# A change to a kernel

A Trainium2 kernel in raw Bass. Each change is traced through the code before it is run; then its result is given, and at the end why.

## The inputs

From the reference program:

~~~python
D_MODEL = 1024
BATCH = 1
SEQ = 1024
DEPTH = 1
MIX_WIDTH = D_MODEL
SGU_WIDTH = MIX_WIDTH // 2
SGU_GROUPS = 8
SGU_GROUP_DIM = SGU_WIDTH // SGU_GROUPS
CHUNK = 128
DIFF_WIDTH = MIX_WIDTH - SGU_WIDTH
DIFF_HEADS = 4
DIFF_HEAD_DIM = DIFF_WIDTH // (2 * DIFF_HEADS)
DIFF_V_DIM = 2 * DIFF_HEAD_DIM
Q_BLOCK = 128
REL_BUCKETS = 32
REL_MAX_DIST = 128
PEER_HEADS = 8
PEER_N_KEYS = 128
PEER_EXPERTS = PEER_N_KEYS * PEER_N_KEYS
PEER_TOPK = 16
PEER_KEY_DIM = 256
PEER_HALF = PEER_KEY_DIM // 2
PEER_TOKEN_BLOCK = 128
IN_COLS = 2 * SGU_WIDTH + 3 * DIFF_WIDTH
N_ADA = 6
EPS = 1e-6
kernel_name = "hybrid_sgu_diffattn_peer_block"
_drawn_inputs = setup_inputs
def setup_inputs(seed: int = 0) -> dict:
    key = jax.random.key(seed)
    ks = jax.random.split(key, 20)
    f32 = jnp.float32
    D = D_MODEL
    nrm = lambda k, shape, s: jax.random.normal(k, shape, f32) * s
    return {
        "x": nrm(ks[0], (BATCH, SEQ, D), 1.0),
        "c": nrm(ks[1], (BATCH, D), 1.0),
        "w_ada": nrm(ks[2], (DEPTH, D, N_ADA * D), 0.5 * D ** -0.5),
        "b_ada": nrm(ks[3], (DEPTH, N_ADA * D), 0.01),
        "norm_g": 1.0 + nrm(ks[4], (DEPTH, 4, D), 0.05),
        "w_in": nrm(ks[5], (DEPTH, D, IN_COLS), D ** -0.5),
        "sgu_ln_g": 1.0 + nrm(ks[6], (DEPTH, SGU_WIDTH), 0.05),
        "sgu_ln_b": nrm(ks[7], (DEPTH, SGU_WIDTH), 0.01),
        "sgu_w": nrm(ks[8], (DEPTH, SGU_GROUPS, CHUNK, CHUNK), CHUNK ** -0.5),
        "sgu_b": 1.0 + nrm(ks[9], (DEPTH, SGU_GROUPS, CHUNK), 0.1),
        "diff_lambda": nrm(ks[10], (DEPTH, 4, DIFF_HEAD_DIM), 0.1),
        "diff_subln_g": 1.0 + nrm(ks[11], (DEPTH, DIFF_V_DIM), 0.05),
        "rel_bias": nrm(ks[12], (REL_BUCKETS, DIFF_HEADS), 0.5),
        "w_out": nrm(ks[13], (DEPTH, MIX_WIDTH, D), MIX_WIDTH ** -0.5),
        "peer_w_query": nrm(ks[14], (DEPTH, D, PEER_HEADS * PEER_KEY_DIM), D ** -0.5),
        "peer_sub_keys": nrm(ks[15], (DEPTH, PEER_HEADS, 2, PEER_N_KEYS, PEER_HALF), PEER_HALF ** -0.5),
        "peer_u": nrm(ks[16], (DEPTH, PEER_EXPERTS, D), D ** -0.5),
        "peer_v": nrm(ks[17], (DEPTH, PEER_EXPERTS, D), D ** -0.5),
    }
def setup_inputs(seed=0):
    import zlib
    import numpy as np
    out = dict(_drawn_inputs(seed))
    spreads = {}
    factors = {'sgu_ln_b': 5.417}
    for name, (base, spread) in spreads.items():
        noise = np.random.default_rng([zlib.crc32(name.encode()), seed]).standard_normal(out[name].shape)
        drawn = base * np.exp(spread * noise) if base else spread * noise
        out[name] = __import__('jax').numpy.asarray(drawn.astype(out[name].dtype))
    for name, factor in factors.items():
        out[name] = (out[name] * factor).astype(out[name].dtype)
    return out
~~~

## The kernel

This version passes the check below. Parts that the changes do not touch are left out, as marked.

~~~python
import math
import concourse.bass as bass
from concourse import mybir
from contextlib import ExitStack
import numpy as np
F32 = mybir.dt.float32
F32R = mybir.dt.float32r
U32 = mybir.dt.uint32
I32 = mybir.dt.int32
ALU = mybir.AluOpType
ACT = mybir.ActivationFunctionType
AX = mybir.AxisListType
P = 128
D = 1024
DC = D // P
S = 1024
TT = S // P
HALF = 512
HEADS = 8
TOPK = 16
NKEY = 128
HC = 2 * HEADS
ETILES = NKEY
# ... lines 24 to 28 left out
NG = 3
# ... lines 30 to 33 left out
NBUF = 4
PICKS = HEADS * TOPK
# ... lines 36 to 39 left out
class Rows:
    STEPS = 2 * NG * PICKS
    U_STEPS = NG * PICKS
    def __init__(self, nc, ctx, h_rows, u_rows, v_rows):
# ... lines 44 to 46 left out
        self.buf = sb("fetched", [P, NBUF, D])
# ... lines 48 to 51 left out
        self.fetched = [sem(f"fetched{i}") for i in range(NBUF)]
        self.consumed, self.gelu_done, self.coef_done = sem("row_consumed"), sem("row_gelu"), sem("row_coef")
# ... lines 54 to 56 left out
    def fetch(self, pool, nc, n):
        table, tile, k = self.step(n)
        if table == 0 and k % TOPK == 0:
            pool.wait_ge(self.index_ready[tile], k // TOPK + 1)
        if n >= NBUF:
            pool.wait_ge(self.consumed, n - NBUF + 1)
        rows = (self.u_rows, self.v_rows)[table]
        nc.gpsimd.indirect_dma_start(self.buf[:, n % NBUF], None, rows,
                                     bass.IndirectOffsetOnAxis(ap=self.at[:, tile, k:k + 1], axis=0)).then_inc(self.fetched[n % NBUF], 16)
# ... lines 66 to 68 left out
    def use(self, dve, nc, n, total=None):
# ... lines 70 to 74 left out
        dve.wait_ge(self.fetched[n % NBUF], 16 * (n // NBUF + 1))
        if n:
            dve.wait_ge(self.consumed, n)
        row, pick = self.buf[:, n % NBUF], self.act[:, tile, k:k + 1]
# ... lines 79 to 86 left out
def row_schedule():
    per_slot = [2] * 16 + [2, 3] * 32 + [4] * 16 + [4, 3] * 16
    done, steps, gelu_at = HEAD_STEPS * HEADS, [], None
    for e, want in enumerate(per_slot):
        if done < Rows.U_STEPS:
            want = min(want, Rows.U_STEPS - done)
# ... lines 93 to 112 left out
def route_and_up(nc, h_hi, h_lo, stage, columns, ident, cols, keys_t, v_cols, v_in, a_in, g_raw, g_in, scores, act_d, gate_d, rows):
    with ExitStack() as ctx:
# ... lines 115 to 122 left out
        g_buf = sb("g_buf", [P, ETILES, GBLK])
# ... lines 124 to 164 left out
        last_n = NQ + ETILES - 1
        steps, in_up, gelu_at = row_schedule()
# ... lines 167 to 171 left out
        def _(sp):
# ... lines 173 to 196 left out
            for e in range(ETILES):
# ... lines 198 to 210 left out
            sp.wait_ge(lo_done, NQ + ETILES)
            for b in range(2):
                sp.dma_start(stage[:, (2 + b) * D:(3 + b) * D], v_cols[b]).then_inc(v_in[b], 16)
            for b in range(2):
                sp.wait_ge(res_out[b], 16 * ETILES // 2)
# ... lines 216 to 218 left out
        def _(act):
# ... lines 220 to 266 left out
            for e in range(ETILES):
# ... lines 268 to 270 left out
                if e == 2:
                    act.wait_ge(tile_routed, 1)
                    nc.scalar.activation(rows.gate[:], rows.gate[:], ACT.Exp).then_inc(exp_done, 1)
# ... lines 274 to 277 left out
                if e == gelu_at:
                    rows.gelu(act, nc)
# ... lines 280 to 363 left out
        def _(pool):
# ... lines 365 to 367 left out
            for n in range(in_up + NBUF):
                rows.fetch(pool, nc, n)
        @block.vector
        def _(dve):
            ch = Chain(dve, dve_step)
            def lo(n):
                dve.wait_ge(hi_done, n + 1)
                nc.vector.tensor_tensor(c_lo[:, n % 2], raw[:, n % 2], c_hi[:, n % 2].bitcast(F32), ALU.subtract).then_inc(lo_done, 1)
            def route(sc, idx_out, shifted_out):
# ... lines 377 to 407 left out
                ch.done(nc.vector.tensor_scalar(shifted_out, best[:], best[:, 0:1], None, ALU.subtract))
# ... lines 409 to 423 left out
            def row_head(tile, u):
                at = slice(u * TOPK, u * TOPK + TOPK)
                head = route([sc_out[:, c, tile] for c in range(2)], idx[:, :, at], rows.gate[:, tile, at])
                next(head)
                next(head)
                nc.vector.scalar_tensor_tensor(out=rows.at[:, tile, at], in0=idx[:, 1, at], scalar=float(NKEY), in1=idx[:, 0, at],
                                               op0=ALU.mult, op1=ALU.add).then_inc(rows.index_ready[tile], 1)
                dve.wait_ge(rows.index_ready[tile], u + 1)
            for u in range(HEADS):
# ... lines 433 to 440 left out
                for n in range(HEAD_STEPS * u, HEAD_STEPS * u + HEAD_STEPS):
                    rows.use(dve, nc, n)
# ... lines 443 to 455 left out
                ch.done(nc.vector.tensor_copy(rt[:, 0:2], idx[:]))
                normalise(rt[:, 2].rearrange("p (h k) -> p h k", h=HEADS), expd[:], HEADS)
                dve.sem_inc(gates_done, 1)
            def copy_turned(r):
                dve.wait_ge(turned, r + 1)
                if r >= 1:
                    dve.wait_ge(p_ready, 16 * r)
                    dve.wait_ge(q_ready, 16 * r)
                ch.done(nc.vector.tensor_copy(idx_t[:], ps_s[:, 1, 0:2]))
                ch.done(nc.vector.tensor_copy(gate_t[:], ps_s[:, 1, 2]))
                ch.done(nc.vector.tensor_scalar(minus_gate_t[:], ps_s[:, 1, 2], -1.0, None, ALU.mult))
                ch.sync()
                dve.sem_inc(turn_copied, 1)
            def first_hots(g):
                if g >= 2:
                    dve.wait_ge(g_done, g - 1)
                t0 = GT * (g % 16)
                nc.vector.tensor_tensor(first_hot[:, g % 2], iota[:].unsqueeze(1).to_broadcast([P, GT, NKEY]),
                                        idx_t[:, 0, t0:t0 + GT].unsqueeze(2).to_broadcast([P, GT, NKEY]), ALU.is_equal).then_inc(q_ready, 1)
            head = None
            for e in range(ETILES):
                if e >= 2 and e + NQ + 1 <= last_n:
                    lo(e + NQ + 1)
                r = e // 16 - 1
                if e % 16 == LAG - 17 and 0 <= r < ND:
                    copy_turned(r)
                if 0 <= e - LAG + 1 < GROUPS:
                    first_hots(e - LAG + 1)
                if e // 16 < ND:
                    if e % 2 == 0:
                        i = e // 2
                        at = slice(i % HEADS * TOPK, i % HEADS * TOPK + TOPK)
                        dve.wait_ge(sc_loaded[i % 2], 16 * (i // 2 + 1))
                        head = route([sc_in[:, i % 2, c] for c in range(2)], idx[:, :, at], shifted[:, at])
                    next(head)
                    if e % 16 == 15:
                        dve.sem_inc(tile_routed, 1)
                if e % 16 == 0 and 0 <= r < ND:
                    finish_gates(r)
                for n in range(*steps[e]):
                    rows.use(dve, nc, n)
                if e == 4:
                    dve.wait_ge(exp_done, 1)
                    gates = rows.gate[:].rearrange("p g (h k) -> p (g h) k", k=TOPK)
                    normalise(gates, gates, NG * HEADS)
                if e % 4 == 3:
                    ch.reset()
GROUP = 4
NGROUP = ETILES // GROUP
def gate_parts(gate_d, m):
    n = TD // GBLK // GROUP
    for i in range(GROUP):
        b = slice(n * i, n * i + n)
        yield b, gate_d[b, :, bass.ds(GROUP * m, GROUP), :].rearrange("b p j t -> p b (j t)")
def down_and_finish(nc, stage, act_d, gate_d, v_cols, v_in, a_in, g_raw, g_in, x_mid, gain, out, rows):
    with ExitStack() as ctx:
        sb = lambda n, s, d=F32: ctx.enter_context(nc.sbuf_tensor(n, s, d))
        sem = lambda n: ctx.enter_context(nc.semaphore(n))
        a_raw = stage[:, 0:2 * TD].rearrange("p (b t) -> p b t", b=2)
        x_rows = stage[:, 0:2 * D].rearrange("p (b n) -> p b n", b=2)
        v_raw = stage[:, 2 * D:4 * D].rearrange("p (b n) -> p b n", b=2)
        v_hi = sb("v_hi", [P, 2, GROUP, D], F32R)
        v_lo = sb("v_lo", [P, 2, GROUP, D], F32R)
        c_hi = sb("coef_hi", [P, 2, GROUP, TD], F32R)
        c_lo = sb("coef_lo", [P, 2, GROUP, TD], F32R)
        acc = sb("acc", [P, ND, D])
        row_sum = sb("row_sum", [P, NG, D])
        gained = rows.buf[:, 0:2]
        ss = sb("y_ss", [P, TT])
        rs = sb("y_rs", [P, TT])
        rr = sb("y_rr", [P, TT])
        eps = sb("y_eps", [P, 1])
        ps = ctx.enter_context(nc.psum_tensor("ps_y", [P, 4, 2, HALF], F32))
        coef, coef_hi, coef_lo = sem("coef"), sem("coef_hi_done"), sem("coef_lo_done")
        vhi_done, vlo_done = sem("vhi_done"), sem("vlo_done")
        group_mm, turn_mm, held_mm, turn_added = sem("group_mm"), sem("turn_mm"), sem("held_mm"), sem("turn_added")
        eps_ready = sem("y_eps_ready")
        x_in = [sem("x_in0"), sem("x_in1")]
        sq_done, root_done, inv_done, out_ready = sem("sq_done"), sem("root_done"), sem("inv_done"), sem("out_ready")
        stored = sem("stored")
# ... lines 536 to 541 stand in the diff
        flat = lambda d: slot(d).rearrange("p a b -> p (a b)")
        is_held = lambda t: NG <= t < NG + HELD
        summed = lambda t: row_sum[:, t] if t < NG else flat(t - NG) if is_held(t) else acc[:, t - NG]
        result = lambda t: row_sum[:, t] if t < NG else acc[:, t - NG]
        block = ctx.enter_context(nc.Block())
        @block.sync
        def _(sp):
            def gates_in(m, p, j):
                if j == 0 and not (isinstance(m, int) and m < 1):
                    sp.wait_ge(coef, GROUP * m)
                b, src = list(gate_parts(gate_d, m + 1))[j]
                sp.dma_start(g_raw[1 - p][:, b].rearrange("p b j t -> p b (j t)"), src).then_inc(g_in[1 - p], 16)
            def load(m, j):
                e = GROUP * m + j
                b = j % 2
                if isinstance(m, int) and m == 0 and j < 2:
                    return
                sp.wait_ge(coef_lo, e - 1)
                sp.dma_start(a_raw[:, b], act_d[bass.ds(e, 1)].rearrange("o p t -> (o p) t")).then_inc(a_in[b], 16)
                sp.wait_ge(vlo_done, e - 1)
                sp.dma_start(v_raw[:, b], v_cols[bass.ds(e, 1)].rearrange("o p d -> (o p) d")).then_inc(v_in[b], 16)
            def group(m, p, last=False):
                for j in range(GROUP):
                    load(m, j)
                    if not last:
                        gates_in(m, p, j)
            sp.wait_ge(rows.consumed, Rows.U_STEPS)
            group(0, 0)
            group(1, 1)
            with loop(nc, sp, 1, NGROUP // 2 - 1) as w:
                group(2 * w, 0)
                group(2 * w + 1, 1)
            group(NGROUP - 2, 0)
            group(NGROUP - 1, 1, last=True)
            for i, t in enumerate(final):
                if i >= 2:
                    sp.wait_ge(out_ready, i - 1)
                else:
                    sp.wait_ge(coef_lo, ETILES)
                sp.dma_start(x_rows[:, i % 2], x_mid[t * P:t * P + P]).then_inc(x_in[i % 2], 16)
                if i >= 1:
                    sp.wait_ge(out_ready, i)
                    sp.dma_start(out[final[i - 1] * P:final[i - 1] * P + P], result(final[i - 1])).then_inc(stored, 16)
            sp.wait_ge(out_ready, TT)
            sp.dma_start(out[final[-1] * P:final[-1] * P + P], result(final[-1])).then_inc(stored, 16)
            sp.wait_ge(stored, 16 * TT)
        @block.scalar
        def _(act):
            def split(m, p, j):
                b = j % 2
                act.wait_ge(v_in[b], 16 * (2 * m + j // 2 + 1))
                if not (isinstance(m, int) and m < 2):
                    act.wait_ge(group_mm, m - 1)
                nc.scalar.activation(v_hi[:, p, j], v_raw[:, b], ACT.Copy).then_inc(vhi_done, 1)
                act.wait_ge(coef, GROUP * m + j + 1)
                nc.scalar.activation(c_hi[:, p, j], a_raw[:, b], ACT.Copy).then_inc(coef_hi, 1)
            def two(w):
                for p in range(2):
                    for j in range(GROUP):
                        split(2 * w + p, p, j)
            if gelu_at is None:
                rows.gelu(act, nc)
            two(0)
# ... lines 605 to 610 stand in the diff
                elif is_held(t):
                    act.wait_ge(held_mm, t - NG + 1)
                else:
                    act.wait_ge(turn_added, turns * (NGROUP - 1) + t - NG - HELD + 1)
                if i >= 2:
                    act.wait_ge(sq_done, i - 1)
                nc.scalar.activation(v_raw[:, i % 2], summed(t), ACT.Square, accum_out=ss[:, t:t + 1]).then_inc(sq_done, 1)
                act.wait_ge(sq_done, i + 1)
                nc.scalar.activation(rs[:, t:t + 1], ss[:, t:t + 1], ACT.Sqrt, bias=eps[:], scale=1.0 / D).then_inc(root_done, 1)
        @block.tensor
        def _(pe):
            def products(d, p, j, opens, closes):
                for i, (c, v) in enumerate(((c_hi, v_hi), (c_hi, v_lo), (c_lo, v_hi))):
                    for half in range(2):
                        mm = pe.matmul(slot(d)[:, half], c[:, p, j, d * P:d * P + P], v[:, p, j, half * HALF:half * HALF + HALF],
                                       start=opens and j == 0 and i == 0, stop=closes and j == GROUP - 1 and i == 2)
                return mm
            def tile(m, p, d, first=False, last=False):
                if d >= HELD:
                    if not (isinstance(m, int) and m == 0 and d == HELD):
                        pe.wait_ge(turn_added, turns * m + d - HELD)
                    for j in range(GROUP):
                        mm = products(d, p, j, True, True)
                    mm.then_inc(turn_mm, 1)
                    return
                for j in range(GROUP):
                    mm = products(d, p, j, first, last)
                if last:
                    mm.then_inc(held_mm, 1)
                elif d == tile_order[-1]:
                    mm.then_inc(group_mm, 1)
            def group(m, p, last=False):
                pe.wait_ge(coef_lo, GROUP * m + GROUP)
                pe.wait_ge(vlo_done, GROUP * m + GROUP)
                for d in tile_order:
                    tile(m, p, d, last=last)
            at_once = [HELD, 0, 1] if turns else tile_order
            for j in range(GROUP):
                pe.wait_ge(coef_lo, j + 1)
                pe.wait_ge(vlo_done, j + 1)
                for d in at_once:
                    mm = products(d, 0, j, True, d >= HELD)
                    if j == GROUP - 1 and d >= HELD:
                        mm.then_inc(turn_mm, 1)
            if turns:
                tile(0, 0, HELD + 1)
                tile(0, 0, 2, first=True)
            else:
                mm.then_inc(group_mm, 1)
            with loop(nc, pe, 0, NGROUP // 2 - 1) as w:
                group(2 * w + 1, 1)
                group(2 * w + 2, 0)
            group(NGROUP - 1, 1, last=True)
        @block.vector
        def _(dve):
            nc.vector.memset(eps[:], EPS).then_inc(eps_ready, 1)
            def add(m, i):
                d = HELD + i
                dve.wait_ge(turn_mm, turns * m + i + 1)
                if m == 0:
                    nc.vector.tensor_copy(acc[:, d], flat(d)).then_inc(turn_added, 1)
                    return
                dve.wait_ge(turn_added, turns * (m - 1) + i + 1)
                nc.vector.tensor_tensor(acc[:, d], flat(d), acc[:, d], ALU.add).then_inc(turn_added, 1)
            def use(n):
                rows.use(dve, nc, n, row_sum)
            def product(m, p, j, i=None):
                b = j % 2
                e = GROUP * m + j
                if j == 0:
                    dve.wait_ge(g_in[p], 16 * GROUP * (m // 2 + 1))
                dve.wait_ge(a_in[b], 16 * (2 * m + j // 2 + 1))
                a = a_raw[:, b].rearrange("p (k t) -> p k t", t=GBLK)
# ... lines 684 to 691 stand in the diff
                nc.vector.tensor_tensor(c_lo[:, p, j], a_raw[:, b], c_hi[:, p, j].bitcast(F32), ALU.subtract).then_inc(coef_lo, 1)
# ... lines 693 to 700 stand in the diff
                    product(m + 1, (m + 1) % 2, j, done if pair else None)
                    done += 2 * pair
                    if j % 2 == 0 and j // 2 < turns:
                        add(m, j // 2)
                    while done < due(m, j):
                        use(done)
                        done += 1
            for i, t in enumerate(final):
                if t < NG:
                    dve.wait_ge(rows.consumed, Rows.STEPS)
                elif is_held(t):
                    dve.wait_ge(sq_done, i + 1)
                else:
                    add(NGROUP - 1, t - NG - HELD)
                    dve.wait_ge(turn_added, turns * (NGROUP - 1) + t - NG - HELD + 1)
                if i >= 2:
                    dve.wait_ge(out_ready, i - 1)
                nc.vector.tensor_tensor(gained[:, i % 2], summed(t), gain[:], ALU.mult).then_inc(dve_step, 1)
                dve.wait_ge(root_done, i + 1)
                nc.vector.reciprocal(rr[:, t:t + 1], rs[:, t:t + 1]).then_inc(inv_done, 1)
                dve.wait_ge(inv_done, i + 1)
                dve.wait_ge(dve_step, i + 1)
                dve.wait_ge(x_in[i % 2], 16 * (i // 2 + 1))
                nc.vector.scalar_tensor_tensor(out=result(t), in0=gained[:, i % 2], scalar=rr[:, t:t + 1], in1=x_rows[:, i % 2],
# ... lines 725 to 732 stand in the diff
VD = 128
NADA = 6
NW = 4
NL = 3
LAM_INIT = 0.8 - 0.6 * math.exp(-0.3 * 0)
RB = 32
RLEN = 3 * P - 1
SGU_G = 8
SW = 512
class Weights:
    def __init__(self, nc, ctx, w_in, stage):
        sb = lambda n, d=F32: ctx.enter_context(nc.sbuf_tensor(n, [P, 2, DC, COLW], d))
        sem = lambda n: ctx.enter_context(nc.semaphore(n))
        self.source = w_in
        self.raw = stage[:].rearrange("p (b k n) -> p b k n", b=2, k=DC)
        self.hi, self.lo = sb("wi_hi", F32R), sb("wi_lo", F32R)
        self.loaded = [sem("wi_in0"), sem("wi_in1")]
        self.hi_done, self.lo_done = sem("wi_hi_done"), sem("wi_lo_done")
    def load(self, sp, g):
        if g >= 2:
            sp.wait_ge(self.lo_done, g - 1)
        sp.dma_start(self.raw[:, g % 2], self.source[g]).then_inc(self.loaded[g % 2], 16)
    def split_hi(self, nc, act, g):
        act.wait_ge(self.loaded[g % 2], 16 * (g // 2 + 1))
        nc.scalar.activation(self.hi[:, g % 2], self.raw[:, g % 2], ACT.Copy).then_inc(self.hi_done, 1)
    def split_lo(self, nc, dve, g):
        dve.wait_ge(self.hi_done, g + 1)
        nc.vector.tensor_tensor(self.lo[:, g % 2], self.raw[:, g % 2], self.hi[:, g % 2].bitcast(F32), ALU.subtract).then_inc(self.lo_done, 1)
class Columns:
    def __init__(self, nc, ctx, stage):
        sem = lambda n: ctx.enter_context(nc.semaphore(n))
        self.raw = stage[:, 2 * D:4 * D].rearrange("p (b k n) -> p b k n", b=2, k=DC)
        self.hi, self.lo = (ctx.enter_context(nc.sbuf_tensor(n, [P, 2, DC, P], F32R)) for n in ("col_hi", "col_lo"))
        self.loaded = [sem("col_in0"), sem("col_in1")]
        self.hi_done, self.lo_done = sem("col_hi_done"), sem("col_lo_done")
        self.ps = ctx.enter_context(nc.psum_tensor("ps_up", [P, 2, 2, HALF], F32))
def modulate_and_norm(nc, x, c_col, w_ada, b_ada, g_col, ident, ones, c_silu, x_t, mod_cols, gain1, gain2, w, z_t, z_n):
    with ExitStack() as ctx:
        sb = lambda n, s, d=F32: ctx.enter_context(nc.sbuf_tensor(n, s, d))
        sems = []
        def sem(n):
            sems.append(ctx.enter_context(nc.semaphore("f1_" + n)))
            return sems[-1]
        wbuf, xs = z_t[:, 0:NW], z_n
        modb = (gain1, gain2)
        squares = w.raw[:, 0, 0:D // COLW].rearrange("p k n -> p (k n)")
        bias = w.raw[:, 1].rearrange("p (i k) n -> p i (k n)", i=2)
        c_wide = sb("c_silu_wide", [P, DC, P])
        gcol = sb("g_col_s", [P, 4, DC])
        craw = sb("c_raw", [P, DC])
        ssq = sb("ssq", [P, TT])
        root = sb("x_root", [P, TT])
        inv = sb("x_inv", [P, TT])
        eps = sb("eps_f1", [P, 1])
        ps_m = ctx.enter_context(nc.psum_tensor("ps_m", [P, 2, HALF], F32))
        ps_c = ctx.enter_context(nc.psum_tensor("ps_c", [P, DC, P], F32))
        ps_x = ctx.enter_context(nc.psum_tensor("ps_x", [P, 2, DC, P], F32))
        c_in, g_in, b_in = sem("c_in"), sem("g_in"), sem("b_in")
        w_ld = [sem(f"w_in{i}") for i in range(NW)]
        x_ld = [sem(f"x_in{i}") for i in range(TT)]
        ready, silu_done, wide_done, ident_done = sem("ready"), sem("silu"), sem("wide"), sem("ident")
        chunk_used, mod_mm, mod_done, cols_mm, cols_done = map(sem, "chunk_used mod_mm mod_done cols_mm cols_done".split())
        sq_done, rt_done, inv_done, scaled, x_turned, x_copied = map(sem, "sq rt inv scaled turned copied".split())
        block = ctx.enter_context(nc.Block())
        @block.sync
        def _(sp):
            sp.dma_start(craw[:], c_col).then_inc(c_in, 16)
            for n in range(2 * DC):
                if n >= NW:
                    sp.wait_ge(chunk_used, n - NW + 1)
                sp.dma_start(wbuf[:, n % NW], w_ada[n // DC, n % DC]).then_inc(w_ld[n % NW], 16)
                if n == NW:
                    sp.dma_start(bias.rearrange("p a b -> p (a b)"), b_ada[0:1, 0:2 * D].to_broadcast([P, 2 * D])).then_inc(b_in, 16)
                    sp.dma_start(gcol[:], g_col).then_inc(g_in, 16)
            sp.wait_ge(sq_done, TT)
            w.load(sp, 0)
        @block.scalar
        def _(act):
            for t in range(TT):
                act.dma_start(xs[:, t], x[t * P:t * P + P]).then_inc(x_ld[t], 16)
# ... lines 813 to 897 left out
def in_project(nc, w, w_ada, b_ada, norm_g, g_col, ident, ones, c_silu, x_t, mod_cols, gain1, gain2, h_hi, h_lo, z_t, z_n, sgu_ln, spent):
    with ExitStack() as ctx:
        sb = lambda n, s, d=F32: ctx.enter_context(nc.sbuf_tensor(n, s, d))
        sem = lambda n: ctx.enter_context(nc.semaphore("f2_" + n))
        NG = 10
# ... lines 903 to 925 left out
        def _(sp):
# ... lines 927 to 932 left out
            def rows(r):
# ... lines 934 to 942 left out
            rows(0)
# ... lines 944 to 951 left out
            rows(1)
# ... lines 953 to 955 left out
            rows(2)
            rows(3)
# ... lines 958 to 1047 left out
        def _(dve):
            dve.sem_inc(mod_done, 1)
            def h_lo_part(k):
                dve.wait_ge(h_hid, k + 1)
                nc.vector.tensor_tensor(h_lo[:, k], x_t[:, k], h_hi[:, k].bitcast(F32), ALU.subtract).then_inc(h_lod, 1)
# ... lines 1053 to 1110 left out
            for t in range(TT):
                ch.done(nc.vector.tensor_scalar(z_n[:, t, 0:SW], z_n[:, t, 0:SW], mv[:, t, 0:1], lni[:, t:t + 1],
                                                ALU.subtract, ALU.mult))
# ... lines 1114 to 1119 left out
def mix(nc, z_t, z_n, stage, sgu_wt, sgu_b, lam_p, subln_col, rel_bias, bucket_hot, tbl_d, ident, cat_hi, cat_lo, w_out, wo_ld):
    with ExitStack() as ctx:
# ... lines 1122 to 1174 left out
        def _(sp):
# ... lines 1176 to 1184 left out
            rows = logit_row[:, 0:HEADS_A * HALF].rearrange("p (h m) -> p h m", h=HEADS_A)
            sp.dma_start(tbl_d.rearrange("h p m -> p h m"), rows[:, :, 0:RLEN]).then_inc(tb_st, 16)
# ... lines 1187 to 1337 left out
        def _(dve):
# ... lines 1339 to 1347 left out
            ch.done(nc.vector.scalar_tensor_tensor(out=neglam[:], in0=lame[:, 1:2], scalar=-LAM_INIT, in1=lame[:, 0:1],
                                                   op0=ALU.add, op1=ALU.subtract))
# ... lines 1350 to 1360 left out
            def mixed_lo(c):
                a = att[:, c % 2, 0:SW].rearrange("p (g t) -> p g t", g=4)
                dve.wait_ge(sgu_hi, c + 1)
                nc.vector.tensor_tensor(cat_lo[:, 0:4, c * P:c * P + P], a, cat_hi[:, 0:4, c * P:c * P + P].bitcast(F32),
                                        ALU.subtract).then_inc(sgu_lo, 1)
# ... lines 1366 to 1439 left out
            for t in range(TT):
# ... lines 1441 to 1443 left out
                nc.vector.scalar_tensor_tensor(out=cat_lo[:, 4:8, t * P:t * P + P],
                                               in0=ps_l[:, t % 2, 0:SW].rearrange("p (g t) -> p g t", g=4), scalar=sgs[:],
                                               in1=cat_hi[:, 4:8, t * P:t * P + P].bitcast(F32),
                                               op0=ALU.mult, op1=ALU.subtract).then_inc(o_lo, 1)
def out_project_and_norm(nc, x, w_out, h_hi, h_lo, mod_cols, gain1, ident, stage, wo_ld, cols, columns, x_mid, h_rows):
    with ExitStack() as ctx:
# ... lines 1450 to 1467 left out
        back_mm, rows_done = sem("back"), sem("rows")
# ... lines 1469 to 1579 left out
        def _(dve):
            nc.vector.memset(eps[:], EPS).then_inc(ready, 1)
            for k in range(DC):
                dve.wait_ge(w_hid, k + 1)
                nc.vector.tensor_tensor(w_lo[:, k], raw[:, k % 2], w_hi[:, k].bitcast(F32), ALU.subtract).then_inc(w_lod, 1)
# ... lines 1585 to 1606 left out
            def modulated(t):
# ... lines 1608 to 1615 left out
                nc.vector.tensor_tensor(h_lo[:, :, t * P:t * P + P], hf[:, t % 2], h_hi[:, :, t * P:t * P + P].bitcast(F32),
                                        ALU.subtract).then_inc(lo_done, 1)
            for t in range(TT):
# ... lines 1619 to 1622 left out
                if t == 3:
                    for n in range(2):
                        dve.wait_ge(columns.hi_done, n + 1)
                        nc.vector.tensor_tensor(columns.lo[:, n], columns.raw[:, n], columns.hi[:, n].bitcast(F32),
                                                ALU.subtract).then_inc(columns.lo_done, 1)
            modulated(TT - 1)
def layout(d):
# ... lines 1630 to 1632 left out
    rows = [0, 1, 2, 5, 3, 4]
    L["w_ada"] = d["w_ada"][0].reshape(DC, P, NADA, D).transpose(2, 0, 1, 3)[rows]
    L["b_ada"] = d["b_ada"].reshape(1, NADA, D)[:, rows].reshape(1, NADA * D)
# ... lines 1636 to 1651 left out
    cols = np.empty((NQ + ETILES, P, DC, P), d["peer_u"].dtype)
    cols[:NQ] = d["peer_w_query"][0].reshape(DC, P, NQ, P).transpose(2, 1, 0, 3)
    cols[NQ:] = d["peer_u"][0].reshape(P, ETILES, DC, P).transpose(1, 3, 2, 0)
    L["cols"] = cols
    L["u_rows"] = d["peer_u"][0].reshape(P, ETILES, D).transpose(1, 0, 2).reshape(ETILES * P, D)
    L["keys_t"] = d["peer_sub_keys"][0].transpose(3, 0, 1, 2).reshape(P, HC, NKEY)
    L["v_cols"] = d["peer_v"][0].reshape(P, ETILES, D).transpose(1, 0, 2)
    return {k: np.ascontiguousarray(v) for k, v in L.items()}
def build(nc, t, scratch="Internal"):
# ... lines 1661 to 1664 left out
    act_d = dram("expert_act", (ETILES, P, TD))
    gate_d = dram("expert_gate", (TD // GBLK, P, ETILES, GBLK))
    with ExitStack() as ctx:
# ... lines 1668 to 1671 left out
        stage = sb("stage", [P, 4 * D])
        with ExitStack() as inner:
# ... lines 1674 to 1692 left out
            g_size = TD * GROUP
# ... lines 1694 to 1697 left out
            g_raw = [g[:, 0:g_size].rearrange("p (b j t) -> p b j t", j=GROUP, t=GBLK) for g in (g_first, h_rows_gates)]
            g_in = [ctx.enter_context(nc.semaphore(n)) for n in ("g_in0", "g_in1")]
            rows = Rows(nc, ctx, h_rows, t["u_rows"], t["v_cols"].rearrange("j p d -> (j p) d"))
            route_and_up(nc, h_hi, h_lo, stage, columns, ident, t["cols"], t["keys_t"], t["v_cols"], v_in, a_in, g_raw, g_in, scores, act_d, gate_d, rows)
        down_and_finish(nc, stage, act_d, gate_d, t["v_cols"], v_in, a_in, g_raw, g_in, x_mid, gain2, t["out"], rows)
# ... lines 1703 to 1712 left out
~~~

## The check

Each version is built for the chip and then run in the instruction-level simulator with its race detector on. The run must end, and the outputs must be finite and agree with the reference within bounds. A version can fail by a data race, a semaphore race, a deadlock, NaN or inf, wrong values, a read of memory that it has not written, or a refusal by the build. The simulator fills memory that was never written with NaN and refuses most reads of bytes that still belong to an earlier tile. The race detector takes semaphore waits and drains, with what follows from them, as order. Queue order serves between TensorE's matmuls and transposes, except in the row-tile case below; on another engine it does not order a compute instruction's write after an earlier compute instruction's read, whatever the distance. It also counts as data races, when nothing orders them, two engines on one PSUM bank and 32-partition quadrant, reads included; two matmuls from different row tiles of one tiling mode into one bank and quadrant; and two Pool instructions in which different Q7 cores both read or both write the same 16 partitions, the cores being counted from each operand's start partition. A wait on an engine's compute instruction covers its earlier compute instructions. Most reads of SBUF or PSUM bytes last written under another tensor's name are refused, padding included.

## Change 1, to the kernel above

~~~diff
--- before.py
+++ after.py
@@ -536,6 +536,8 @@
         dve_step = sem("dve_step_b")
         in_up, gelu_at = row_schedule()[1:]
         turns = ND - HELD
+        def due(m, j):
+            return in_up + (Rows.STEPS - in_up) * (GROUP * m + j + 1) // (GROUP * NGROUP - GROUP)
         tile_order = {0: [0, 1, 2, 3], 2: [HELD, 0, HELD + 1, 1, 2]}[turns]
         final = list(range(NG)) + [NG + d for d in tile_order]
         slot = lambda d: ps[:, min(d, HELD)]
@@ -605,6 +607,7 @@
             with loop(nc, act, 1, NGROUP // 2) as w:
                 two(w)
             act.wait_ge(eps_ready, 1)
+            act.wait_ge(vlo_done, ETILES)
             for i, t in enumerate(final):
                 if t < NG:
                     act.wait_ge(rows.consumed, Rows.STEPS)
@@ -684,8 +687,6 @@
                 nc.vector.tensor_tensor(a, a, g_raw[p][:, :, j], ALU.mult).then_inc(coef, 1)
                 if i is not None:
                     use(i)
-                dve.wait_ge(vhi_done, e + 1)
-                nc.vector.tensor_tensor(v_lo[:, p, j], v_raw[:, b], v_hi[:, p, j].bitcast(F32), ALU.subtract).then_inc(vlo_done, 1)
                 if i is not None:
                     use(i + 1)
                 dve.wait_ge(coef_hi, e + 1)
@@ -693,8 +694,6 @@
             for j in range(GROUP):
                 product(0, 0, j)
             done = in_up
-            def due(m, j):
-                return in_up + (Rows.STEPS - in_up) * (GROUP * m + j + 1) // (GROUP * NGROUP - GROUP)
             for m in range(NGROUP - 1):
                 for j in range(GROUP):
                     pair = done + 2 <= due(m, j)
@@ -725,8 +724,22 @@
                                                op0=ALU.mult, op1=ALU.add).then_inc(out_ready, 1)
         @block.gpsimd
         def _(pool):
-            for n in range(in_up + NBUF, Rows.STEPS):
-                rows.fetch(pool, nc, n)
+            def v_low(e):
+                b, p, j = e % 2, e // GROUP % 2, e % GROUP
+                pool.wait_ge(vhi_done, e + 1)
+                nc.gpsimd.tensor_tensor(v_lo[:, p, j], v_raw[:, b], v_hi[:, p, j].bitcast(F32), ALU.subtract).then_inc(vlo_done, 1)
+            for e in range(GROUP):
+                v_low(e)
+            fetched = in_up + NBUF
+            for q in range(ETILES - GROUP):
+                until = min(Rows.STEPS, NBUF + due(q // GROUP, q % GROUP))
+                while fetched < until - 2:
+                    rows.fetch(pool, nc, fetched)
+                    fetched += 1
+                v_low(q + GROUP)
+                while fetched < until:
+                    rows.fetch(pool, nc, fetched)
+                    fetched += 1
 COLW = 256
 HEADS_A = 4
 DH = 64
~~~

### Trace

1. The diff, in order.
- `due(m, j)` moves up to function scope, with the same formula.
- ACT gains `act.wait_ge(vlo_done, ETILES)` before the final loop.
- `product` on DVE loses `wait_ge(vhi_done, e + 1)` and the subtraction into `v_lo[:, p, j]` with its `vlo_done` increment.
- The inner `due` is removed.
- Pool gains `v_low(e)`, which reads `v_raw[:, b]` and `v_hi[:, p, j]`, writes `v_lo[:, p, j]` and increments `vlo_done`. The row fetches are interleaved with it.

2. Indices and names. `v_low` uses b = e % 2, p = e // 4 % 2, j = e % 4. `product` used b = j % 2 and p = m % 2 with e = 4m + j. For e = 0 both give (0,0,0); for e = 69, (1,1,1); for e = 127, (1,1,3). Four calls come first, then q = 0..123 gives e = 4..127, so there are 128 increments, matching `ETILES`. `due` needs only `in_up`, which is bound on the line above `turns`. No tensor is added.

3. Is the Pool instruction legal? All three operands are SBUF, [128, 1024], starting at partition 0; no PSUM is touched. The Trainium skill lists elementwise `tensor_tensor` as GpSimd work, slower than on VectorE and fp32 inside. The F32R output and the bitcast F32 input are the forms DVE used. The Trainium skill does not say that GpSimd may not write that dtype. Every operand starts at partition 0, so core k always serves the same 16 partitions, and no two cores share a block.

4. Does Pool read `v_raw` and `v_hi` after they are written? `split` on ACT waits for `v_in[b]`, writes `v_hi` and increments `vhi_done`. Pool waits `vhi_done >= e + 1`. The load and the high part both come through that wait.

5. Can Pool overwrite `v_lo` while PE still reads it? For e = 8 the slot is (0,0), last read by group 0. ACT runs `act.wait_ge(group_mm, m - 1)`, here 1, before it writes `v_hi` for e = 8. Pool's wait for `vhi_done >= 9` therefore follows that PE group. For e = 127, m = 31 and ACT waits for 30, which covers group 29, the last user of p = 1.

6. Which orders left with DVE's `vhi_done` wait?
- `c_lo[:, p, j]` also has to follow PE's read from group m - 2. DVE still waits `coef_hi >= e + 1`; ACT increments that in the same `split`, after its `group_mm` wait.
- ACT's rewrite of `v_hi` must follow Pool's earlier read. `group_mm` came from PE after `pe.wait_ge(vlo_done, GROUP * m + GROUP)`, so Pool's read had finished.
- SP's rewrite of `v_raw[b]` for e waits `vlo_done >= e - 1`, so tile e - 2 is finished on Pool. ACT's read of it came earlier, behind `vhi_done`.
- `a_raw` is guarded by `coef_lo`, still on DVE.

7. Does the tail race? ACT's Square writes `v_raw[:, i % 2]`, which Pool reads last for e = 126 and 127. For i = 0 the old wait on `rows.consumed` covered this only while DVE did the subtraction. The added `vlo_done >= 128` covers Pool's reads, and through Pool's `vhi_done >= 128` also ACT's own earlier reads of `v_raw`. `x_rows` is columns 0 to 2047 of `stage`; `v_raw` begins at 2048. `gained` reuses `rows.buf`, but DVE first waits `consumed >= 768`, hence after every fetch has landed and been used.

8. Is `vlo_done` unambiguous? Only Pool increments it, by 1, in queue order, and a wait on an engine's compute instruction covers its earlier compute instructions. PE's `j + 1`, SP's `e - 1` and ACT's 128 each point at a definite instruction.

9. Can Pool block on a fetch while DVE needs a later `v_low`? At the start Pool holds at `v_low(0..3)`. The route phase already fetched rows through `in_up + 3`. DVE runs `product(0,0,0..3)` without uses. SP first waits `consumed >= 384`. DVE's third product needs SP's `load(0, 2)`, and DVE makes no use before it in this function, so the passing order shows those uses already done earlier. `load(0, 2)` then needs `vlo_done >= 1`, from `v_low(0)`, whose data was preloaded. `load(0, 3)` needs 2. This start moves forward.

10. A middle trip q = 4m + j. Before `v_low(q + 4)`, Pool fetches at most index `due + 1`; that fetch waits `consumed >= due - 2`, so use `due - 3` must be done. Can DVE get there in its trip q without `v_low(q + 4)`?
- Its product, e = q + 4, needs `a_in`. SP issues that after the v load of q + 3, which needs `v_low(q + 1)`.
- `coef_hi` for e needs the v load of e, which needs `vlo_done >= q + 3`, that is `v_low(q + 2)`. It also needs `group_mm >= m`, hence group m - 1, whose v tiles end at 4m - 1.
- `add(m, j // 2)` needs group m, whose tiles end at 4m + 3 <= q + 3, from Pool's trip q - 1 or earlier. With turns = 2, its second turned tile waits for `turn_added` from `add(m, 0)`, made at j = 0, before j = 2 asks for it.
- The gates for m + 1 follow `load(m, 3)`, which needs `v_low(4m + 1)`.

None of these needs `v_low(q + 4)`.

11. Can DVE in turn lack a row? After Pool's trip q - 1, rows through `due(q - 1) + 3` are fetched, so the pair inside `product` is present. Before its next `v_low`, Pool reaches `due(q) + 1`, beyond the last use `due(q) - 1`. The fetches after `v_low` need uses only through `due(q) - 1`, which DVE finishes in trip q. `v_low` itself needs ACT's split e, held by split e - 1's wait for `coef >= e`, from an earlier product. The suspected cycle does not exist.

12. Last trip: q = 123, `due(30, 3)` = 768, `until` = min(768, 772) = 768. Pool fetches to 765, runs `v_low(127)`, then fetches 766 and 767, unless they were fetched already. All 768 rows are fetched once, in order, so `fetched[n % 4]` counts stay the same.

13. With the subtraction gone, do the two paired uses clash? `use` has `dve.wait_ge(self.consumed, n)` for the previous use, so `row_sum` is ordered without the spacer. The remaining lines of `use` are left out.

14. Weighing. The arithmetic is the same fp32 subtraction, so values should hold. The riskiest new access is Pool's read of `v_raw` against ACT's final Square, closed by `act.wait_ge(vlo_done, ETILES)`. The Pool interleave is closed by the counts in steps 9 to 12. What remains is a builder rule on Pool's F32R output, for which nothing printed speaks. The forecast is a pass.

Verdict before the run: it passes the check (chance of passing: 86 in 100).

### Result

The version passed the check. It also gave the right result on a Trainium2 chip.

## Why change 1 passed

A near version failed with a data race:

~~~text
RaceCondition: Single-core race (core 0)
WRITE(stage) without proper synchronization with prior op READ(stage) which is Pool instruction #905, but this WRITE is only synchronized with Pool instructions through #901.
Prior Instruction I-21374 :  PL TensorTensor wait:S[vhi_done]>=127 out=[dt.float32r@v_lo_set+6144:[[8192, 128], [1, 1024]]] in=[dt.float32@stage_set+2048:[[4096, 128], [1, 1024]], dt.float32@v_hi_set+6144:[[8192, 128], [1, 1024]]] op=AluOpType.subtract  update:S[vlo_done]++1
[cut]
~~~

From that version to this one:

~~~diff
--- before.py
+++ after.py
@@ -608,4 +608,5 @@
                 two(w)
             act.wait_ge(eps_ready, 1)
+            act.wait_ge(vlo_done, ETILES)
             for i, t in enumerate(final):
                 if t < NG:
~~~

The weakest spot is the end. ACT's final `Square` writes `v_raw[:, i % 2]`, part of `stage`, and the reader of those bytes has moved from DVE to Pool. For i = 0, t is 0, so its wait is `rows.consumed` at `Rows.STEPS`, a DVE count; it covered the subtraction only while DVE ran it.

Without that cover, ACT's order with Pool comes through `split` for e = 127: its `v_in` load was issued after SP's `vlo_done >= 126`, which covers `v_low(0)` to `v_low(125)`. `v_low(126)` is left open.

The near version's message shows this. I-21374 waits `vhi_done >= 127`, writes `v_lo` at 6144 (p = 1, j = 2) and reads `stage` at 2048, so it is `v_low(126)`. The message as cut does not name the writer. The line that removes the race stands on ACT just before the final loop, and `Square` is the only instruction of that loop that writes `v_raw[:, 0]`, first at i = 0 and again at each even i. #901 is likely `v_low(125)`.

`act.wait_ge(vlo_done, ETILES)` is the only differing line. Only Pool increments `vlo_done`, 128 times, so the wait covers e = 126 and 127. The rule is the check's, and the message applies it: a compute instruction's write on another engine needs a wait, or an order that follows from waits and drains, behind the prior read's completion.

The loop's reuses of `v_hi`, `v_raw` and `c_lo` remain guarded by `group_mm`, `vlo_done` and `coef_hi`.

The trace in hindsight. The forecast was right. Step 7 decided it, naming the `Square` write, the lost cover of `rows.consumed` and the added wait.

In step 12 the exception applies: SP's `Rows.U_STEPS` wait needs `in_up` of at least 384 for the kernel to end, so `due(30, 2)` is at least 764 and `until` is 768 at q = 122. Rows 766 and 767 are thus fetched before `v_low(127)`.

The doubt of steps 3 and 14 about Pool writing F32R is settled by the build and the chip run. Steps 9 to 12 agree with the run ending. Step 9 leaned partly on the passing order, and step 13 on lines of `use` that are left out.

To carry over. When work moves from one engine to another, list every later write to the buffers it reads, and check that each one's wait follows the new engine's last reads; a count kept by the old engine no longer covers them unless the old engine has itself waited for them, directly or through others.
